# A change to a kernel

A Trainium2 kernel in raw Bass. Each change is traced through the code before it is run; then its result is given, and at the end why.

## The inputs

From the reference program:

~~~python
D_MODEL = 1024
BATCH = 1
SEQ = 512
DEPTH = 2
MEM_LEN = 256
D_FF = ((8 * D_MODEL // 3 + 255) // 256) * 256
D_MIX = D_MODEL
W_A = 3 * D_MIX // 8
W_B = 3 * D_MIX // 8
W_C = D_MIX - W_A - W_B
RG_BLOCK = 64
RG_HEADS = W_A // RG_BLOCK
RG_CONV_K = 4
RG_C = 8.0
GLA_HEADS = 4
GLA_DV = W_B // GLA_HEADS
GLA_DK = GLA_DV // 2
GLA_RANK = 16
GLA_TAU = 16.0
GLA_CHUNK = 64
CONV_K = 31
CONV_GROUPS = 4
XA_HEADS = 4
XA_HEAD_DIM = D_MODEL // XA_HEADS
ALPHA = (2.0 * DEPTH) ** 0.25
BETA = (8.0 * DEPTH) ** -0.25
EPS = 1e-5
SPLIT_SIZES = (W_A, W_A, GLA_HEADS * GLA_DK, GLA_HEADS * GLA_DK, W_B, W_B, GLA_RANK, 2 * W_C)
N_IN_COLS = 2 * W_A + 2 * GLA_HEADS * GLA_DK + 2 * W_B + GLA_RANK + 2 * W_C
kernel_name = "hybrid_rglru_gla_conformer_deepnorm"
~~~

The reference program's inputs, by name, type and shape:

~~~text
x: float32 [1, 512, 1024]
mem: float32 [1, 256, 1024]
ffn1_w_in: float32 [2, 1024, 5632]
ffn1_w_out: float32 [2, 2816, 1024]
ln1_g: float32 [2, 1024]
ln1_b: float32 [2, 1024]
mix_w_in: float32 [2, 1024, 2448]
rg_conv_w: float32 [2, 4, 384]
rg_conv_b: float32 [2, 384]
rg_w_r: float32 [2, 6, 64, 64]
rg_b_r: float32 [2, 384]
rg_w_i: float32 [2, 6, 64, 64]
rg_b_i: float32 [2, 384]
rg_lambda: float32 [2, 384]
gla_w_gate: float32 [2, 16, 192]
gla_b_gate: float32 [2, 192]
gla_norm_g: float32 [2, 96]
cv_dw_w: float32 [2, 31, 256]
cv_dw_b: float32 [2, 256]
cv_gn_g: float32 [2, 256]
cv_gn_b: float32 [2, 256]
mix_w_out: float32 [2, 1024, 1024]
ln2_g: float32 [2, 1024]
ln2_b: float32 [2, 1024]
xa_w_q: float32 [2, 1024, 1024]
xa_w_kv: float32 [2, 1024, 2048]
xa_w_o: float32 [2, 1024, 1024]
ln3_g: float32 [2, 1024]
ln3_b: float32 [2, 1024]
ffn2_w_in: float32 [2, 1024, 5632]
ffn2_w_out: float32 [2, 2816, 1024]
ln4_g: float32 [2, 1024]
ln4_b: float32 [2, 1024]
~~~

## The kernel

This version passes the check below. Parts that the changes do not touch are left out, as marked.

~~~python
import concourse.bass as bass
from concourse import mybir
from contextlib import ExitStack
F32 = mybir.dt.float32
F32R = mybir.dt.float32r
U32 = mybir.dt.uint32
ALU = mybir.AluOpType
ACT = mybir.ActivationFunctionType
AX = mybir.AxisListType
LAYERS = 2
SEQ = 512
D = 1024
MEM = 256
D_FF = 2816
P = 128
KT = D // P
FT = D_FF // P
TT = SEQ // P
ALPHA = (2.0 * LAYERS) ** 0.25
EPS = 1e-5
W_A, W_B, W_C = 384, 384, 256
AT, CT = W_A // P, W_C // P
RG_K, CONV_K = 4, 31
HEADS, DK, DV, RANK, CHUNK = 4, 48, 96, 16, 64
# ... lines 25 to 33 left out
S_IN = (0, 119)
S_OUT = (44, 163)
S_MIX, S_K, S_MIXOUT, S_V, S_Q, S_AO = 60, 79, 87, 95, 103, 111
SLOTS = 179
V_SLOT = 11
# ... lines 39 to 46 left out
def ring(layer, s):
    return (layer * SLOTS + s) % SPLIT
HALF = SEQ // 2
HALVES = (slice(0, HALF), slice(HALF, SEQ))
BY_HALVES = (True, False, True, True)
WHOLE = (KT - 1, KT, KT - 2, KT - 1)
# ... lines 53 to 57 left out
def z_count(layer, n, part):
    return layer * ZS + Z_BASE[n] + part + 1
def sum_count(layer, n, m):
# ... lines 61 to 66 stand in the diff
V_CW = 64
V_CB = V_CW + RG_K * AT
# ... lines 69 to 77 left out
NV = V_GB + CT
VECTOR_LOADS = 4 + HEADS
# ... lines 80 to 87 stand in the diff
             ("ya", 1, 1, ("g", 2)), ("ya", 2, 0, ("ya", 0))]
MIX_SLOT = {(k, i): n if n < V_SLOT else n + 2 for n, (k, i, _, _) in enumerate(MIX_STEPS)}
MIX_BANK = {(k, i): b for k, i, b, _ in MIX_STEPS}
# ... lines 91 to 94 left out
def pieces(s):
    if S_MIXOUT <= s < S_V:
        return 2 + HEADS
    if s - S_MIX == MIX_SLOT["k", 0]:
        return 3
# ... lines 100 to 106 stand in the diff
EV = {e: n + 1 for n, e in enumerate(EVAC)}
MIX_ORDER = [("r", 0), ("r", 1), ("r", 2), ("h", 0), ("h", 1), ("h", 2), ("h", 3),
             ("c", 0), ("c", 1)]
MIXED = [("r", 0), ("r", 1), ("r", 2), ("h", 0), ("h", 1), ("h", 2), ("c", 0), ("c", 1)]
# ... lines 111 to 113 left out
U_SPACE = 1088
SHIFT = U_SPACE + KT * MEM - 6 * SEQ
U_BANK = (6, 7, 4, 5)
def hybrid_decoder(nc, x_in, mem_in, consts_in, vecs_in, mats_in, w_in1, w_out1, w_in2, w_out2,
                   w_mix, w_v, w_mixout, w_kv, w_q, w_o, out):
    ctx = ExitStack()
    with ctx:
        def sb(name, shape, dt=F32):
            return ctx.enter_context(nc.sbuf_tensor(name, shape, dt))
# ... lines 123 to 130 stand in the diff
        work = sb("work", [P, 4, SEQ])
        consts = sb("consts", [P, NC_])
        vecs = sb("vecs", [P, NV])
        mats = sb("mats", [P, 1024])
        small = sb("small", [P, 48])
# ... lines 136 to 143 left out
        with ExitStack() as part:
            tmp = part.enter_context(nc.sbuf_tensor("tmp", [P, 2 * FT * SEQ], F32))
        def overlay(name, at, shape):
            with ExitStack() as part:
                part.enter_context(nc.sbuf_tensor("before_" + name, [P, at], F32))
                return part.enter_context(nc.sbuf_tensor(name, shape, F32R))
# ... lines 150 to 153 left out
        v_hi = overlay("v_hi", 18 * SEQ + SHIFT, [P, 2, D])[:, :, :]
        v_lo = overlay("v_lo", 22 * SEQ + SHIFT, [P, 2, D])[:, :, :]
        q_hi = overlay("q_hi", 26 * SEQ + SHIFT, [P, KT, SEQ])[:, :, :]
# ... lines 157 to 164 stand in the diff
        not_start = consts[:, C_START:C_START + SEQ]
        average = consts[:, C_AVG:C_AVG + 1].to_broadcast([P, P])
        def bank(b, rows=P, cols=SEQ):
            return psum[0:rows, b, 0:cols]
# ... lines 169 to 185 left out
        XA_W, U_W = SEQ + RG_K - 1, SEQ + CONV_K - 1
        u_pad = tmp[:, 0:CT * U_W].rearrange("p (t s) -> p t s", t=CT)
        xa_pad = tmp[:, U_SPACE:U_SPACE + AT * XA_W].rearrange("p (t s) -> p t s", t=AT)
# ... lines 189 to 205 left out
        SCORES = [tiles_of(37, 2), work[:, 0:2, :].rearrange("p t s -> p (t s)")]
# ... lines 207 to 222 left out
        vectors_loaded, mem_loaded = sem("vectors_loaded"), sem("mem_loaded")
# ... lines 224 to 226 left out
        slot_multiplied = sem("slot_multiplied")
        eps_set, block32_set = sem("eps_set"), sem("block32_set")
        x_hi_made = sem("x_hi_made")
        x_split = sem("x_split")
        gate_silu = sem("gate_silu")
        h_made = sem("h_made")
# ... lines 233 to 238 left out
        root_ready = sem("root_ready")
# ... lines 240 to 245 stand in the diff
        xc_ready = sem("xc_ready")
# ... lines 247 to 356 left out
        def _(pool):
            def split(layer, s):
                n = layer * SLOTS + s
                pool.wait_ge(w_hi_made, n + 1)
                width = slot_width(s)
                nc.gpsimd.tensor_tensor(w_lo[:, n % SPLIT, 0:width], raw[:, n % RAW, 0:width],
                                        w_hi[:, n % SPLIT, 0:width].bitcast(F32),
                                        ALU.subtract).then_inc(slot_split, 1)
            def split_first_x():
                for k in range(KT):
                    pool.wait_ge(x_hi_made, k + 1)
                    nc.gpsimd.tensor_tensor(act_lo[:, k, :], x[:, k, :],
                                            act_hi[:, k, :].bitcast(F32),
# ... lines 370 to 386 stand in the diff
            for layer in range(0, LAYERS):
                if layer == 0:
                    slots(layer, 0, 2)
# ... lines 390 to 398 stand in the diff
                    nc.gpsimd.tensor_tensor(act_lo[:, k, :], mixed_tile(k),
                                            act_hi[:, k, :].bitcast(F32),
# ... lines 401 to 407 stand in the diff
                nc.tensor.matmul(o, a_hi, b_hi, start=start, stop=False)
                nc.tensor.matmul(o, a_hi, b_lo, start=False, stop=False)
                return nc.tensor.matmul(o, a_lo, b_hi, start=False, stop=stop)
            def weight(r, u):
                return w_hi[:, r, u * P:(u + 1) * P], w_lo[:, r, u * P:(u + 1) * P]
# ... lines 413 to 416 left out
            def slot_ready(layer, s):
                pe.wait_ge(slot_split, layer * SLOTS + s + 1)
            def tile_of(layer, s, o, operand, n, start=True, stop=True, hi_arrived=None,
                        lo_arrived=None):
                r = ring(layer, s)
                hi_ready(layer, s)
                for k in range(n):
                    hi = weight(r, k)[0]
                    b_hi, b_lo = operand(k)
                    if hi_arrived:
                        hi_arrived(k)
                    nc.tensor.matmul(o, hi, b_hi, start=start and k == 0, stop=False)
                    if lo_arrived:
                        lo_arrived(k)
                    nc.tensor.matmul(o, hi, b_lo, start=False, stop=False)
                slot_ready(layer, s)
                for k in range(n):
                    last = nc.tensor.matmul(o, weight(r, k)[1], operand(k)[0],
                                            start=False, stop=stop and k == n - 1)
                last.then_inc(slot_multiplied, 1)
# ... lines 437 to 454 left out
            def first_pair(layer, s, n, hi_arrived, lo_arrived, act=act):
                slot_ready(layer, s)
                slot_ready(layer, s + 1)
                for k in range(n):
# ... lines 459 to 465 left out
                    for j in range(2):
                        last = nc.tensor.matmul(bank(j), weight(ring(layer, s + j), k)[0], b_lo,
                                                start=False, stop=k == n - 1)
                        if k == n - 1:
                            last.then_inc(slot_multiplied, 1)
            def x_arrived(layer, n):
                return (lambda k: pe.wait_ge(x_hi_made, x_count(layer, n, k)),
                        lambda k: pe.wait_ge(x_split, x_count(layer, n, k)))
# ... lines 474 to 550 stand in the diff
                                            start=start and source is sources[0],
# ... lines 552 to 559 left out
            def stats_rest(layer, n, h):
                cols = tokens_in(n, h)
                rest = range(WHOLE[n], KT) if BY_HALVES[n] else range(KT - 1, KT)
                part = rest[0] + len(rest) * (h + 1) - 1
                pe.wait_ge(z_added, z_count(layer, n, part))
                column_means(mean_of(n, h), [x[:, m, :] for m in rest], cols, False,
                             not BY_HALVES[n])
                pe.wait_ge(z_squared, z_count(layer, n, part))
                column_means(square_mean_of(n, h), [zsq(m) for m in rest], cols, False,
                             True).then_inc(stats_ready, 1)
            def ffn(layer, f, n):
# ... lines 571 to 587 stand in the diff
                    return lambda u: (h_hi[:, FT // 2 * r + u, :], h_lo[:, FT // 2 * r + u, :])
                for m in range(KT - 1):
                    if m >= 2:
# ... lines 591 to 597 stand in the diff
                        w, v = weight(ring(layer, s + r), u)[0], FT // 2 * r + u
                        nc.tensor.matmul(o, w, h_hi[:, v, cols], start=v == 0, stop=False)
                        nc.tensor.matmul(o, w, h_lo[:, v, cols], start=False, stop=False)
                def lo_passes(r, o, cols):
                    for u in range(FT // 2):
                        v = FT // 2 * r + u
                        last = nc.tensor.matmul(o, weight(ring(layer, s + r), u)[1], h_hi[:, v, cols],
                                                start=False, stop=v == FT - 1)
                    return last
                m = KT - 1
# ... lines 608 to 614 stand in the diff
                lo_passes(0, o, a)
                hi_ready(layer, s + 1)
# ... lines 617 to 623 stand in the diff
                hi_passes(0, 4, FT // 2, o, b)
                lo_passes(0, o, b).then_inc(slot_multiplied, 1)
                hi_passes(1, 0, FT // 2, o, b)
                stats_first(layer, n, 1)
                lo_passes(1, o, b).then_inc(slot_multiplied, 1)
# ... lines 629 to 635 left out
            def mixer(layer):
                E = layer * EVACS
                def project(kind, i):
# ... lines 639 to 647 stand in the diff
# ... lines 648 to 738 left out
                def memory_key(m):
                    if m == 0:
                        pe.wait_ge(mem_split, layer + 1)
                    if m < 2:
                        pe.wait_ge(evac, E + EV["ya", m + 1])
                    else:
# ... lines 745 to 753 stand in the diff
                recurrent_gates(1)
                project("k", 0)
# ... lines 756 to 907 left out
        def _(act):
            A = nc.scalar.activation
            def vec(c, rows=P):
                return vecs[0:rows, c:c + 1]
# ... lines 912 to 917 left out
            def w_hi_of(n):
                if n >= SPLIT:
                    act.wait_ge(slot_multiplied, n - SPLIT + 1)
                if n < TOTAL:
                    act.wait_ge(raw_loaded[n % RAW], raw_count(n))
                    width = slot_width(n % SLOTS)
                    A(w_hi[:, n % SPLIT, 0:width], raw[:, n % RAW, 0:width],
                      ACT.Copy).then_inc(w_hi_made, 1)
            def step(layer, s):
                w_hi_of(layer * SLOTS + s + SPLIT)
            w_hi_of(0)
            w_hi_of(1)
# ... lines 930 to 935 stand in the diff
                    act.wait_ge(z_summed, sum_count(layer, n, m - 2))
                A(zsq(m)[:, cols], x[:, m, cols], ACT.Square).then_inc(z_squared, 1)
            def root_table():
                A(small[:, 46:47], small[:, 47:48], ACT.Abs_reciprocal_sqrt)
            def silu_table():
                A(small[:, 46:47], small[:, 47:48], ACT.Silu)
            def square_of_mean(layer, n, h):
                act.wait_ge(stats_ready, group(layer, n, h))
                A(var[:, tokens_in(n, h)], mean_of(n, h), ACT.Square).then_inc(mean_squared, 1)
            def root(layer, n, h):
                act.wait_ge(var_ready, group(layer, n, h))
                A(first_root_of(n, h), var[:, tokens_in(n, h)],
                  ACT.Abs_reciprocal_sqrt).then_inc(root_ready, 1)
            def affine(layer, n, k, cols):
                act.wait_ge(y_centered, x_count(layer, n, k, 1 if cols.start else 0) - KT)
                c = V_LN + 16 * n + k
                return A(x[:, k, cols], x[:, k, cols], ACT.Identity, bias=vec(c + 8), scale=vec(c))
# ... lines 953 to 965 left out
            def scaled_by_halves(layer, n, next_s, square_b):
                square_of_mean(layer, n, 0)
                root(layer, n, 0)
                w_hi_of(next_s)
                scaled_pair(layer, n, 0, 0)
                scaled_pair(layer, n, 0, 2)
                square_b()
                w_hi_of(next_s + 1)
                square_of_mean(layer, n, 1)
                scaled_pair(layer, n, 0, 4)
                root(layer, n, 1)
                scaled_pair(layer, n, 0, 6)
# ... lines 978 to 992 stand in the diff
                s0 = layer * SLOTS + S_OUT[f]
                for m in range(KT - 1):
# ... lines 995 to 1003 stand in the diff
                    return lam[:, n * AT:(n + 1) * AT]
                if part == 0:
                    act.wait_ge(vectors_loaded, (layer + 1) * VECTOR_LOADS * 16)
# ... lines 1007 to 1015 left out
            def mixer(layer):
                def read(kind, i):
                    step(layer, S_MIX + MIX_SLOT[kind, i])
                    return bank(MIX_BANK[kind, i])
# ... lines 1020 to 1048 left out
                def memory_key(m):
                    step(layer, S_K + m)
                    A(k_st[:, m, :], bank((m + 1) % 2, P, MEM), ACT.Copy).then_inc(kv_read, 1)
                def hi(k):
                    kind, i = MIXED[k]
                    if kind == "r":
                        act.wait_ge(rg_mixed, layer * AT + i + 1)
# ... lines 1056 to 1064 stand in the diff
                A(KK[0], read("k", 0), ACT.Copy).then_inc(evac, 1)
# ... lines 1066 to 1143 left out
            def attention(layer):
# ... lines 1145 to 1198 left out
                root_table()
# ... lines 1200 to 1211 stand in the diff
                    "a p n -> (a p) n")).then_inc(vectors_loaded, 16)
                m = mats_in[bass.ds(layer, 1)].rearrange("a p n -> (a p) n")
                act.dma_start(mats[:, 0:2 * AT * P], m[:, 0:2 * AT * P]).then_inc(vectors_loaded, 16)
                act.dma_start(mats[0:DK, 2 * AT * P:],
                              m[0:DK, 2 * AT * P:]).then_inc(vectors_loaded, 16)
# ... lines 1217 to 1229 left out
        def _(dve):
# ... lines 1231 to 1238 left out
            for part in range(4):
                dve.wait_ge(x_loaded[part], 16)
            def vec(c, rows=P):
# ... lines 1242 to 1255 stand in the diff
                    dve.drain()
# ... lines 1257 to 1262 stand in the diff
            def variance(layer, n, h, eps):
# ... lines 1264 to 1266 left out
                V.tensor_scalar(v, v, 0.0, eps, ALU.max, ALU.add).then_inc(var_ready, 1)
            def scale(layer, n, h):
# ... lines 1269 to 1301 left out
            def norm_by_halves(layer, n, eps, added_b):
# ... lines 1303 to 1308 stand in the diff
                    centered_pair(n, h, 2)
                    scale(layer, n, h)
                    normed_pair(n, h, 0)
                    normed_pair(n, h, 2)
# ... lines 1313 to 1339 stand in the diff
                    return lam[:, n * AT:(n + 1) * AT]
# ... lines 1341 to 1362 left out
                V.tensor_scalar(l(12), l(9), -8.0, None, ALU.mult).then_inc(lam_ready, 1)
# ... lines 1364 to 1371 stand in the diff
                                    ALU.mult, ALU.add)
                    for j in range(RG_K - 1):
# ... lines 1374 to 1479 left out
                        gn_scaled, 1)
# ... lines 1481 to 1491 stand in the diff
                scanned(0)
# ... lines 1493 to 1596 left out
def kernel(**inputs):
# ... lines 1598 to 1601 left out
    L = LAYERS
# ... lines 1603 to 1614 left out
    xa, ya = m[:, :, 0:384], m[:, :, 384:768]
    q, k = m[:, :, 768:960], m[:, :, 960:1152]
    v, g, lrw = m[:, :, 1152:1536], m[:, :, 1536:1920], m[:, :, 1920:1936]
    ca, cg = m[:, :, 1936:2192], m[:, :, 2192:2448]
# ... lines 1619 to 1627 left out
    parts = {"xa": xa, "ya": ya, "k": pairs(k), "q": pairs(q), "g": gg, "ca": ca, "cg": cg}
# ... lines 1629 to 1633 left out
    for n, (kind, i) in enumerate(MIX_ORDER):
        rows, at = {"r": (P, i * P), "h": (DV, W_A + i * DV), "c": (P, W_A + W_B + i * P)}[kind]
# ... lines 1636 to 1643 left out
    vecs = np.zeros((L, P, NV), f32)
# ... lines 1645 to 1692 left out
~~~

## The check

Each version is built for the chip and then run in the instruction-level simulator with its race detector on. The run must end, and the outputs must be finite and agree with the reference within bounds. A version can fail by a data race, a semaphore race, a deadlock, NaN or inf, wrong values, a read of memory that it has not written, or a refusal by the build. The simulator fills memory that was never written with NaN and refuses most reads of bytes that still belong to an earlier tile.

## Change 1, to the kernel above

~~~diff
--- before.py
+++ after.py
@@ -61,6 +61,26 @@
     return layer * SUMS + SUM_BASE[n] + m + 1
 def group(layer, n, h):
     return layer * GROUPS + G_BASE[n] + h + 1
+ROW = SEQ + 2
+RAW_NORMS = (0, 2, 3)
+PART_BASE, PARTS = {0: 0, 2: 9, 3: 19}, 28
+def later(layer, n):
+    return n in RAW_NORMS and (layer, n) != (LAYERS - 1, 3)
+def raw_part(layer, n, k, h=0):
+    part = k if k < WHOLE[n] or h == 0 else KT + k - WHOLE[n]
+    return layer * PARTS + PART_BASE[n] + part + 1
+def raw_norm(layer, n):
+    return layer * len(RAW_NORMS) + RAW_NORMS.index(n)
+def norm_of(layer, f):
+    if f:
+        return layer, 2
+    return (layer - 1, 3) if layer else None
+def hidden_bank(layer, f, i, g):
+    return 2 * ((i + (1 if norm_of(layer, f) else 0)) % 2) + g
+def out_bank(layer, f, m, h=0):
+    if norm_of(layer, f):
+        return 1 if h else 2 + m % 2
+    return 3 if h else m % 2
 def x_count(layer, n, k, h=0):
     return KT + layer * XS + X_BASE[n] + h * KT + k + 1
 V_LN = 0
@@ -80,8 +100,8 @@
 C_ID, C_B64, C_MASK, C_START, C_AVG = 0, 128, 256, 384, 896
 C_ONE = C_O96 = C_START
 NC_ = 897
-MIX_STEPS = [("xa", 0, 0, None), ("xa", 1, 1, None), ("xa", 2, 0, ("xa", 0)),
-             ("cg", 0, 1, ("xa", 1)), ("ca", 0, 2, None), ("k", 0, 0, ("xa", 2)),
+MIX_STEPS = [("xa", 0, 0, None), ("xa", 1, 1, None), ("xa", 2, 0, None),
+             ("cg", 0, 1, None), ("ca", 0, 2, None), ("k", 0, 0, ("xa", 2)),
              ("k", 1, 1, ("cg", 0)), ("q", 0, 0, ("k", 0)), ("q", 1, 1, ("k", 1)),
              ("cg", 1, 0, ("q", 0)), ("ca", 1, 3, None), ("g", 0, 1, ("q", 1)),
              ("g", 1, 0, ("cg", 1)), ("g", 2, 1, ("g", 0)), ("ya", 0, 0, ("g", 1)),
@@ -100,7 +120,7 @@
     return HEADS if s - S_MIX in [MIX_SLOT["g", j] for j in range(DVT)] else 1
 def raw_count(n):
     return 16 * sum(pieces(i % SLOTS) for i in range(n % RAW, n + 1, RAW))
-EVAC = ([("xa", 0), ("xa", 1), ("xa", 2), ("cg", 0), ("k", 0), ("k", 1), ("q", 0), ("q", 1),
+EVAC = ([("xa", 2), ("cg", 0), ("k", 0), ("k", 1), ("q", 0), ("q", 1),
          ("cg", 1)] + [("v", t) for t in range(4)] +
         [("g", 0), ("g", 1), ("g", 2), ("ya", 0), ("ya", 1), ("ya", 2)])
 EVACS = len(EVAC)
@@ -123,8 +143,8 @@
         def sem(name):
             return ctx.enter_context(nc.semaphore(name))
         x = sb("x", [P, KT, SEQ])
-        act_hi = sb("act_hi", [P, KT, SEQ], F32R)
-        act_lo = sb("act_lo", [P, KT, SEQ], F32R)
+        acts_hi = sb("acts_hi", [P, KT, ROW], F32R)
+        acts_lo = sb("acts_lo", [P, KT, ROW], F32R)
         raw = sb("raw", [P, RAW, UNITS * P])
         w_hi = sb("w_hi", [P, SPLIT, UNITS * P], F32R)
         w_lo = sb("w_lo", [P, SPLIT, UNITS * P], F32R)
@@ -157,8 +177,19 @@
         q_lo = overlay("q_lo", 34 * SEQ + SHIFT, [P, KT, SEQ])[:, :, :]
         pT_hi = overlay("pT_hi", 4 * SEQ, [P, 2, SEQ])[:, :, :]
         pT_lo = overlay("pT_lo", 14 * SEQ + SHIFT, [P, 2, SEQ])[:, :, :]
+        z2_hi = overlay("z2_hi", 4 * SEQ, [P, KT, ROW])[:, :, :]
+        z2_lo = overlay("z2_lo", 4 * SEQ + KT * ROW, [P, KT, ROW])[:, :, :]
+        x0_hi = overlay("x0_hi", 28 * SEQ, [P, KT, SEQ])[:, :, :]
+        x0_lo = overlay("x0_lo", 36 * SEQ, [P, KT, SEQ])[:, :, :]
+        x3_hi = overlay("x3_hi", 6 * SEQ, [P, KT, SEQ])[:, :, :]
+        x3_lo = overlay("x3_lo", 14 * SEQ, [P, KT, SEQ])[:, :, :]
         region_end = ctx.enter_context(nc.sbuf_tensor("region", [P, 2 * FT * SEQ], F32))
         psum = ctx.enter_context(nc.psum_tensor("psum", [P, 8, SEQ], F32))
+        act_hi, act_lo = acts_hi[:, :, 0:SEQ], acts_lo[:, :, 0:SEQ]
+        RAW_Z = {0: (acts_hi, acts_lo), 2: (z2_hi, z2_lo), 3: (acts_hi, acts_lo)}
+        NORMED = {0: (x0_hi, x0_lo), 1: (act_hi, act_lo), 2: (act_hi, act_lo), 3: (x3_hi, x3_lo)}
+        sums = small[:, 0:4]
+        minus_sums = small[:, 4:6]
         ident = consts[:, C_ID:C_ID + P]
         block64 = consts[:, C_B64:C_B64 + P]
         score_mask = consts[:, C_MASK:C_MASK + P].bitcast(U32)
@@ -240,6 +271,10 @@
         half_done = sem("half_done")
         mean_squared = sem("mean_squared")
         y_centered = sem("y_centered")
+        raw_hi_made, raw_lo_made = sem("raw_hi_made"), sem("raw_lo_made")
+        raw_sums_read = sem("raw_sums_read")
+        raw_normed = sem("raw_normed")
+        x_returned = sem("x_returned")
         evac = sem("evac")
         lam_log, lam_q, lam_tanh, lam_ready = (sem("lam_log"), sem("lam_q"), sem("lam_tanh"),
                                                sem("lam_ready"))
@@ -370,17 +405,20 @@
                                             ALU.subtract).then_inc(x_split, 1)
             def split_x(layer, n, h, k):
                 cols = HALVES[h]
+                hi, lo = NORMED[n]
                 pool.wait_ge(x_hi_made, x_count(layer, n, k + 1, h))
-                nc.gpsimd.tensor_tensor(act_lo[:, k:k + 2, cols], x[:, k:k + 2, cols],
-                                        act_hi[:, k:k + 2, cols].bitcast(F32),
+                nc.gpsimd.tensor_tensor(lo[:, k:k + 2, cols], x[:, k:k + 2, cols],
+                                        hi[:, k:k + 2, cols].bitcast(F32),
                                         ALU.subtract).then_inc(x_split, 2)
             def after_norm(layer, s, x_layer, n):
                 split(layer, s)
-                split_x(x_layer, n, 0, 0)
                 split(layer, s + 1)
-                for h in range(2):
-                    for k in range(0 if h else 2, KT, 2):
-                        split_x(x_layer, n, h, k)
+                for k in range(0, KT, 2):
+                    split_x(x_layer, n, 0, k)
+                split(layer, s + 2)
+                for k in range(0, KT, 2):
+                    split_x(x_layer, n, 1, k)
+                split(layer, s + 3)
             def slots(layer, s0, s1):
                 for s in range(s0, s1):
                     split(layer, s)
@@ -390,9 +428,9 @@
                     split_first_x()
                 else:
                     after_norm(layer, 0, layer - 1, 3)
-                slots(layer, 2, S_MIX)
+                slots(layer, 4 if layer else 2, S_MIX)
                 after_norm(layer, S_MIX, layer, 0)
-                slots(layer, S_MIX + 2, S_K + 2)
+                slots(layer, S_MIX + 4, S_K + 2)
                 for k in range(AT):
                     split(layer, S_K + 2 + k)
                     pool.wait_ge(mixed_hi, layer * MIXT + k + 1)
@@ -401,7 +439,7 @@
                                             ALU.subtract).then_inc(mixed_split, 1)
                 slots(layer, S_K + 2 + AT, S_IN[1])
                 after_norm(layer, S_IN[1], layer, 2)
-                slots(layer, S_IN[1] + 2, SLOTS)
+                slots(layer, S_IN[1] + 4, SLOTS)
         @block.tensor
         def _(pe):
             def passes(o, a_hi, a_lo, b_hi, b_lo, start, stop):
@@ -474,77 +512,70 @@
             def first_x():
                 return (lambda k: pe.wait_ge(x_hi_made, k + 1),
                         lambda k: pe.wait_ge(x_split, k + 1))
-            def first_pair_by_halves(layer, s, x_layer, n):
-                def hi_by_hi(g, k, cols, start=False):
-                    nc.tensor.matmul(psum[:, g, cols], weight(ring(layer, s + g), k)[0],
-                                     act_hi[:, k, cols],
-                                     start=start, stop=False)
-                def lo_by_hi(g, k, cols):
-                    nc.tensor.matmul(psum[:, g, cols], weight(ring(layer, s + g), k)[1],
-                                     act_hi[:, k, cols],
-                                     start=False, stop=False)
-                def hi_by_lo(g, k, cols, stop=False):
-                    return nc.tensor.matmul(psum[:, g, cols], weight(ring(layer, s + g), k)[0],
-                                            act_lo[:, k, cols],
-                                            start=False, stop=stop)
-                def x_hi(h, k):
-                    pe.wait_ge(x_hi_made, x_count(x_layer, n, k + 1, h))
-                def x_lo(h, k):
-                    pe.wait_ge(x_split, x_count(x_layer, n, k + 1, h))
-                a, b = HALVES
+            def raw_pair(layer, s, x_layer, n):
+                z_hi, z_lo = RAW_Z[n]
+                def half(j, h, between=None):
+                    r = ring(layer, s + j)
+                    cols = slice(HALF, ROW) if h else HALVES[0]
+                    o = psum[:, 2 * j + h, 0:HALF + 2 * h]
+                    for k in range(KT):
+                        pe.wait_ge(raw_hi_made, raw_part(x_layer, n, k, h))
+                        nc.tensor.matmul(o, weight(r, k)[0], z_hi[:, k, cols],
+                                         start=k == 0, stop=False)
+                        nc.tensor.matmul(o, weight(r, k)[1], z_hi[:, k, cols],
+                                         start=False, stop=False)
+                        pe.wait_ge(raw_lo_made, raw_part(x_layer, n, k, h))
+                        last = nc.tensor.matmul(o, weight(r, k)[0], z_lo[:, k, cols],
+                                                start=False, stop=k == KT - 1)
+                        if between and k == 5:
+                            between()
+                    return last
+                slot_ready(layer, s)
+                half(0, 0, lambda: stats_rest(x_layer, n, 1))
+                half(0, 1).then_inc(slot_multiplied, 1)
+                slot_ready(layer, s + 1)
+                half(1, 0)
+                half(1, 1).then_inc(slot_multiplied, 1)
+            def pair_by_halves(layer, s, outs, x_layer, n):
+                x_hi, x_lo = NORMED[n]
+                def hi_by_hi(j, h):
+                    cols = HALVES[h]
+                    for k in range(KT):
+                        pe.wait_ge(x_hi_made, x_count(x_layer, n, k // 2 * 2 + 1, h))
+                        nc.tensor.matmul(outs[j][:, cols], weight(ring(layer, s + j), k)[0],
+                                         x_hi[:, k, cols], start=h == 0 and k == 0, stop=False)
+                def lo_by_hi(j, h):
+                    cols = HALVES[h]
+                    for k in range(KT):
+                        last = nc.tensor.matmul(outs[j][:, cols], weight(ring(layer, s + j), k)[1],
+                                                x_hi[:, k, cols], start=False,
+                                                stop=j == 1 and h == 1 and k == KT - 1)
+                    return last
+                def hi_by_lo(j, h):
+                    cols = HALVES[h]
+                    for k in range(KT):
+                        pe.wait_ge(x_split, x_count(x_layer, n, k // 2 * 2 + 1, h))
+                        last = nc.tensor.matmul(outs[j][:, cols], weight(ring(layer, s + j), k)[0],
+                                                x_lo[:, k, cols], start=False,
+                                                stop=j == 0 and h == 1 and k == KT - 1)
+                    return last
                 hi_ready(layer, s)
-                for k in range(0, 4, 2):
-                    x_hi(0, k)
-                    for u in range(k, k + 2):
-                        hi_by_hi(0, u, a, start=u == 0)
-                    slot_ready(layer, s)
-                    for u in range(k, k + 2):
-                        lo_by_hi(0, u, a)
-                stats_rest(x_layer, n, 1)
+                pe.wait_ge(raw_sums_read, 2 * raw_norm(x_layer, n) + 1)
+                hi_by_hi(0, 0)
+                hi_by_lo(0, 0)
+                slot_ready(layer, s)
+                lo_by_hi(0, 0)
+                hi_by_hi(0, 1)
+                lo_by_hi(0, 1)
                 hi_ready(layer, s + 1)
-                for k in range(4):
-                    hi_by_hi(1, k, a, start=k == 0)
-                for k in range(0, 4, 2):
-                    x_lo(0, k)
-                    for u in range(k, k + 2):
-                        hi_by_lo(0, u, a)
-                        hi_by_lo(1, u, a)
-                for k in range(4, KT, 2):
-                    x_hi(0, k)
-                    for u in range(k, k + 2):
-                        hi_by_hi(0, u, a)
-                        lo_by_hi(0, u, a)
-                        hi_by_hi(1, u, a)
+                hi_by_hi(1, 0)
+                hi_by_lo(1, 0)
+                hi_by_lo(0, 1).then_inc(slot_multiplied, 1)
+                hi_by_hi(1, 1)
+                hi_by_lo(1, 1)
                 slot_ready(layer, s + 1)
-                for k in range(KT):
-                    lo_by_hi(1, k, a)
-                for k in range(4, KT, 2):
-                    x_lo(0, k)
-                    for u in range(k, k + 2):
-                        hi_by_lo(0, u, a)
-                for k in range(0, KT, 2):
-                    x_hi(1, k)
-                    for u in range(k, k + 2):
-                        hi_by_hi(0, u, b)
-                        lo_by_hi(0, u, b)
-                        hi_by_hi(1, u, b)
-                    if k >= 4:
-                        for u in range(k, k + 2):
-                            hi_by_lo(1, u, a)
-                    if k:
-                        x_lo(1, k - 2)
-                        for u in range(k - 2, k):
-                            hi_by_lo(0, u, b)
-                for k in range(KT // 2):
-                    lo_by_hi(1, k, b)
-                x_lo(1, KT - 2)
-                hi_by_lo(0, KT - 2, b)
-                hi_by_lo(0, KT - 1, b, stop=True).then_inc(slot_multiplied, 1)
-                for k in range(KT // 2, KT):
-                    lo_by_hi(1, k, b)
-                for k in range(KT):
-                    last = hi_by_lo(1, k, b, stop=k == KT - 1)
-                last.then_inc(slot_multiplied, 1)
+                lo_by_hi(1, 0)
+                lo_by_hi(1, 1).then_inc(slot_multiplied, 1)
             def column_means(o, sources, cols, start, stop):
                 for source in sources:
                     last = nc.tensor.matmul(o, average, source[:, cols],
@@ -571,17 +602,27 @@
                 base = layer * (2 * FT) + f * FT
                 def pair(i):
                     s = S_IN[f] + 2 * i
-                    if i >= 2:
+                    outs = [bank(hidden_bank(layer, f, i, g)) for g in range(2)]
+                    if raw and i == 1:
+                        pair_by_halves(layer, s, outs, *raw)
+                        return
+                    if raw and i == 2:
+                        pe.wait_ge(raw_sums_read, 2 * raw_norm(*raw) + 2)
+                    elif i >= 2:
                         pe.wait_ge(gate_silu, base + i - 1)
                         pe.wait_ge(h_made, base + i - 1)
+                    if raw and not f and i == 3:
+                        pe.wait_ge(x_returned, 2 * layer)
+                    operand = normed if raw and not f and i == 2 else act
                     for g in range(2):
-                        tile_of(layer, s + g, bank(2 * (i % 2) + g), act, KT)
-                if f == 0 and layer == 0:
+                        tile_of(layer, s + g, outs[g], operand, KT)
+                def normed(k):
+                    return x3_hi[:, k, :], x3_lo[:, k, :]
+                raw = norm_of(layer, f)
+                if raw:
+                    raw_pair(layer, S_IN[f], *raw)
+                else:
                     first_pair(layer, S_IN[f], KT, *first_x())
-                elif f == 0:
-                    first_pair_by_halves(layer, S_IN[f], layer - 1, 3)
-                else:
-                    first_pair_by_halves(layer, S_IN[f], layer, 2)
                 for i in range(1, FT):
                     pair(i)
                 def hidden(r):
@@ -591,7 +632,8 @@
                         pe.wait_ge(z_added, z_count(layer, n, m - 2))
                     for r in range(2):
                         pe.wait_ge(h_split, base + (r + 1) * FT // 2)
-                        tile_of(layer, S_OUT[f] + 2 * m + r, bank(m % 2), hidden(r), FT // 2,
+                        tile_of(layer, S_OUT[f] + 2 * m + r, bank(out_bank(layer, f, m)),
+                                hidden(r), FT // 2,
                                 r == 0, r == 1)
                 def hi_passes(r, u0, u1, o, cols):
                     for u in range(u0, u1):
@@ -608,7 +650,7 @@
                 s = S_OUT[f] + 2 * m
                 a, b = HALVES
                 pe.wait_ge(z_added, z_count(layer, n, m - 2))
-                o = psum[:, m % 2, a]
+                o = psum[:, out_bank(layer, f, m), a]
                 hi_ready(layer, s)
                 hi_passes(0, 0, FT // 2, o, a)
                 slot_ready(layer, s)
@@ -617,7 +659,7 @@
                 hi_passes(1, 0, FT // 2, o, a)
                 slot_ready(layer, s + 1)
                 lo_passes(1, o, a).then_inc(half_done, 1)
-                o = psum[:, 3, b]
+                o = psum[:, out_bank(layer, f, m, 1), b]
                 hi_passes(0, 0, 4, o, b)
                 stats_first(layer, n, 0)
                 stats_rest(layer, n, 0)
@@ -639,9 +681,16 @@
                     free = BANK_FREE[kind, i]
                     if free:
                         pe.wait_ge(evac, E + EV[free])
-                    if kind == "ca":
+                    if (kind, i) == ("ca", 0):
+                        pe.wait_ge(raw_sums_read, 2 * raw_norm(layer, 0) + 2)
+                    if (kind, i) == ("ca", 1):
                         pe.wait_ge(xc_ready, layer * AT + AT)
-                    tile_of(layer, S_MIX + MIX_SLOT[kind, i], bank(MIX_BANK[kind, i]), act, KT)
+                    if (kind, i) == ("k", 0):
+                        pe.wait_ge(x_returned, 2 * layer + 1)
+                    tile_of(layer, S_MIX + MIX_SLOT[kind, i], bank(MIX_BANK[kind, i]),
+                            normed if (kind, i) == ("ca", 0) else act, KT)
+                def normed(k):
+                    return x0_hi[:, k, :], x0_lo[:, k, :]
                 def recurrent_gates(t):
                     pe.wait_ge(xc_ready, layer * AT + t + 1)
                     for g in range(2):
@@ -745,9 +794,8 @@
                         pe.wait_ge(kv_read, layer * 12 + m - 1)
                     tile_of(layer, S_K + m, bank((m + 1) % 2, P, MEM),
                             lambda k: (mem_hi[:, k, :], mem_lo[:, k, :]), KT)
-                first_pair_by_halves(layer, S_MIX, layer, 0)
-                project("xa", 2)
-                project("cg", 0)
+                raw_pair(layer, S_MIX, layer, 0)
+                pair_by_halves(layer, S_MIX + 2, [bank(0), bank(1)], layer, 0)
                 pe.wait_ge(vectors_loaded, (layer + 1) * VECTOR_LOADS * 16)
                 project("ca", 0)
                 recurrent_gates(0)
@@ -930,6 +978,14 @@
             for k in range(KT):
                 act.wait_ge(x_loaded[k // 2], 16)
                 A(act_hi[:, k, :], x[:, k, :], ACT.Copy).then_inc(x_hi_made, 1)
+            def raw_hi(layer, n, m, cols):
+                c = V_LN + 16 * n
+                z_hi = RAW_Z[n][0]
+                if m == 0:
+                    A(z_hi[:, :, SEQ:ROW],
+                      vecs[:, c:c + 2 * KT].rearrange("p (w k) -> p k w", w=2), ACT.Copy)
+                A(z_hi[:, m, cols], x[:, m, cols], ACT.Identity,
+                  scale=vec(c + m)).then_inc(raw_hi_made, 1)
             def square(layer, n, m, part, cols):
                 act.wait_ge(z_added, z_count(layer, n, part))
                 if m >= 2:
@@ -978,15 +1034,77 @@
                 for k in range(0, KT, 2):
                     scaled_pair(layer, n, 1, k)
                 silu_table()
+            def scaled_later(layer, n, next_s, square_b, to):
+                hi = NORMED[n][0]
+                def affines(h, k):
+                    affine(layer, n, k, HALVES[h])
+                    affine(layer, n, k + 1, HALVES[h])
+                def copied(h, k):
+                    cols = HALVES[h]
+                    A(hi[:, k:k + 2, cols], x[:, k:k + 2, cols], ACT.Copy).then_inc(x_hi_made, 2)
+                def sums_of(j):
+                    act.wait_ge(slot_multiplied, next_s + j + 1)
+                    o = to(j)
+                    A(sums[:, 2 * j:2 * j + 2], psum[:, 2 * j + 1, HALF:HALF + 2], ACT.Copy)
+                    A(o[:, HALVES[0]], psum[:, 2 * j, HALVES[0]], ACT.Copy)
+                    A(o[:, HALVES[1]], psum[:, 2 * j + 1, HALVES[0]],
+                      ACT.Copy).then_inc(raw_sums_read, 1)
+                square_of_mean(layer, n, 0)
+                root(layer, n, 0)
+                w_hi_of(next_s)
+                affines(0, 0)
+                affines(0, 2)
+                square_b()
+                w_hi_of(next_s + 1)
+                if n != 2:
+                    act.wait_ge(slot_multiplied, next_s)
+                act.drain()
+                copied(0, 0)
+                copied(0, 2)
+                square_of_mean(layer, n, 1)
+                affines(0, 4)
+                root(layer, n, 1)
+                affines(0, 6)
+                act.drain()
+                copied(0, 4)
+                copied(0, 6)
+                for k in range(0, KT, 2):
+                    affines(1, k)
+                    act.drain()
+                    copied(1, k)
+                    if k == 0:
+                        sums_of(0)
+                        w_hi_of(next_s + 2)
+                    if k == 4:
+                        w_hi_of(next_s + 3)
+                sums_of(1)
+                silu_table()
+            def returned(n, parts):
+                for part in parts:
+                    back, k = (act_hi, act_lo)[part // 4], part % 4 * 2
+                    last = A(back[:, k:k + 2, :], NORMED[n][part // 4][:, k:k + 2, :], ACT.Copy)
+                return last
             def ffn(layer, f, n):
                 base = layer * (2 * FT) + f * FT
                 s0 = layer * SLOTS + S_IN[f]
+                raw = norm_of(layer, f)
                 for i in range(FT):
+                    if raw and i == 0:
+                        act.wait_ge(raw_normed, raw_norm(*raw) + 1)
+                        A(work[:, 0, :], work[:, 0, :], ACT.Silu,
+                          bias=sums[:, 1:2]).then_inc(gate_silu, 1)
+                        continue
                     w_hi_of(s0 + 2 * i + SPLIT)
                     if i >= 2:
                         act.wait_ge(h_made, base + i - 1)
-                    A(work[:, i % 2, :], bank(2 * (i % 2)), ACT.Silu).then_inc(gate_silu, 1)
+                    if raw and not f and i == 1:
+                        act.wait_ge(x_split, x_count(*raw, KT - 1, 1))
+                        returned(3, range(0, 4))
+                    A(work[:, i % 2, :], bank(hidden_bank(layer, f, i, 0)),
+                      ACT.Silu).then_inc(gate_silu, 1)
                     w_hi_of(s0 + 2 * i + 1 + SPLIT)
+                    if raw and not f and i == 1:
+                        returned(3, range(4, 8)).then_inc(x_returned, 1)
                     if f == 0 and i in (4, 5):
                         decay_rates(layer, i - 4)
                 root_table()
@@ -995,9 +1113,22 @@
                     for r in range(2):
                         w_hi_of(s0 + 2 * m + r + SPLIT)
                     square(layer, n, m, m, slice(0, SEQ))
+                    if later(layer, n):
+                        raw_hi(layer, n, m, slice(0, SEQ))
                 square(layer, n, KT - 1, KT - 1, HALVES[0])
-                scaled_by_halves(layer, n, s0 + 16,
-                                 lambda: square(layer, n, KT - 1, KT, HALVES[1]))
+                if not later(layer, n):
+                    scaled_by_halves(layer, n, s0 + 16,
+                                     lambda: square(layer, n, KT - 1, KT, HALVES[1]))
+                    return
+                raw_hi(layer, n, KT - 1, HALVES[0])
+                def square_b():
+                    square(layer, n, KT - 1, KT, HALVES[1])
+                    raw_hi(layer, n, KT - 1, HALVES[1])
+                if f:
+                    scaled_later(layer, n, s0 + 16, square_b, lambda j: work[:, 3 * j, :])
+                else:
+                    scaled_later(layer, n, s0 + 16, square_b,
+                                 lambda j: xa_pad[:, j, RG_K - 1:])
             def decay_rates(layer, part):
                 lm = vecs[:, V_LAM:V_LAM + AT]
                 def l(n):
@@ -1056,9 +1187,12 @@
                     if kind == "h":
                         act.wait_ge(head_mixed, layer * DVT + i + 1)
                     A(act_hi[:, k, :], mixed_tile(k), ACT.Copy).then_inc(mixed_hi, 1)
-                for t in range(AT):
-                    A(xa_pad[:, t, RG_K - 1:], read("xa", t), ACT.Copy).then_inc(evac, 1)
+                act.wait_ge(x_split, x_count(layer, 0, KT - 1, 1))
+                returned(0, range(0, 4))
+                A(xa_pad[:, 2, RG_K - 1:], read("xa", 2), ACT.Copy).then_inc(evac, 1)
+                returned(0, range(4, 6))
                 A(CC[0], read("cg", 0), ACT.Sigmoid).then_inc(evac, 1)
+                returned(0, range(6, 8)).then_inc(x_returned, 1)
                 step(layer, S_MIX + MIX_SLOT["ca", 0])
                 rg_sigmoids(0)
                 rg_sigmoids(1)
@@ -1200,12 +1334,16 @@
                 for m in range(KT - 2):
                     step(layer, S_AO + m)
                     square(layer, 2, m, m, slice(0, SEQ))
-                square(layer, 2, KT - 2, KT - 2, HALVES[0])
-                square(layer, 2, KT - 1, KT - 1, HALVES[0])
+                    raw_hi(layer, 2, m, slice(0, SEQ))
+                for m in range(KT - 2, KT):
+                    square(layer, 2, m, m, HALVES[0])
+                    raw_hi(layer, 2, m, HALVES[0])
                 def square_b():
                     for i in range(2):
                         square(layer, 2, KT - 2 + i, KT + i, HALVES[1])
-                scaled_by_halves(layer, 2, layer * SLOTS + S_IN[1], square_b)
+                        raw_hi(layer, 2, KT - 2 + i, HALVES[1])
+                scaled_later(layer, 2, layer * SLOTS + S_IN[1], square_b,
+                             lambda j: work[:, 3 * j, :])
             for layer in range(0, LAYERS):
                 act.drain()
                 act.dma_start(vecs[:, :], vecs_in[bass.ds(layer, 1)].rearrange(
@@ -1242,14 +1380,27 @@
                 return vecs[0:rows, c:c + 1]
             def done(layer, s):
                 dve.wait_ge(slot_multiplied, layer * SLOTS + s + 1)
-            def residual(layer, n, s0, per_tile, alpha, between=None):
+            def raw_lo(layer, n, m, h, cols):
+                c = V_LN + 16 * n
+                z_hi, z_lo = RAW_Z[n]
+                dve.wait_ge(raw_hi_made, raw_part(layer, n, m, h))
+                if m == 0:
+                    V.tensor_tensor(z_lo[:, :, SEQ:ROW],
+                                    vecs[:, c:c + 2 * KT].rearrange("p (w k) -> p k w", w=2),
+                                    z_hi[:, :, SEQ:ROW].bitcast(F32), ALU.subtract)
+                V.scalar_tensor_tensor(z_lo[:, m, cols], x[:, m, cols], vec(c + m),
+                                       z_hi[:, m, cols].bitcast(F32), ALU.mult,
+                                       ALU.subtract).then_inc(raw_lo_made, 1)
+            def residual(layer, n, s0, per_tile, alpha, between=None, at=lambda m: m % 2):
                 dve.drain()
                 V.memset(work[:, 0:2, :], 0.0)
+                if later(layer, n):
+                    dve.wait_ge(vectors_loaded, (layer + 1) * VECTOR_LOADS * 16)
                 for m in range(WHOLE[n]):
                     if between and m in between:
                         between[m]()
                     done(layer, s0 + (m + 1) * per_tile - 1)
-                    V.scalar_tensor_tensor(x[:, m, :], x[:, m, :], alpha, bank(m % 2), ALU.mult,
+                    V.scalar_tensor_tensor(x[:, m, :], x[:, m, :], alpha, bank(at(m)), ALU.mult,
                                            ALU.add).then_inc(z_added, 1)
                     if m == KT - 1:
                         return
@@ -1257,6 +1408,8 @@
                     V.tensor_tensor(zsum, zsum, x[:, m, :], ALU.add)
                     dve.wait_ge(z_squared, z_count(layer, n, m))
                     V.tensor_tensor(zsqsum, zsqsum, zsq(m), ALU.add).then_inc(z_summed, 1)
+                    if later(layer, n):
+                        raw_lo(layer, n, m, 0, slice(0, SEQ))
             def half_added(m, b, cols, alpha):
                 V.scalar_tensor_tensor(x[:, m, cols], x[:, m, cols], alpha, psum[:, b, cols],
                                        ALU.mult, ALU.add).then_inc(z_added, 1)
@@ -1303,6 +1456,9 @@
                 for h in range(2):
                     if h:
                         added_b()
+                    if later(layer, n):
+                        for m in range(WHOLE[n], KT):
+                            raw_lo(layer, n, m, h, HALVES[h])
                     dve.wait_ge(mean_squared, group(layer, n, h))
                     variance(layer, n, h, eps)
                     centered_pair(n, h, 0)
@@ -1313,27 +1469,46 @@
                     for k in range(4, KT, 2):
                         centered_pair(n, h, k)
                         normed_pair(n, h, k)
+            def normed_sums(layer, n, j, to):
+                dve.wait_ge(raw_sums_read, 2 * raw_norm(layer, n) + j + 1)
+                t = to.rearrange("p (h s) -> p h s", h=2)
+                V.tensor_scalar(minus_sums[:, j:j + 1], sums[:, 2 * j:2 * j + 1], -1.0, None,
+                                ALU.mult)
+                dve.drain()
+                V.scalar_tensor_tensor(t, psum[:, 6:8, HALVES[0]], minus_sums[:, j:j + 1], t,
+                                       ALU.mult, ALU.add)
+                dve.drain()
+                return V.tensor_tensor(t, t, psum[:, 4:6, HALVES[0]], ALU.mult)
             def ffn(layer, f, n):
                 base = layer * (2 * FT) + f * FT
+                raw = norm_of(layer, f)
+                if raw:
+                    normed_sums(*raw, 0, work[:, 0, :]).then_inc(raw_normed, 1)
+                    normed_sums(*raw, 1, work[:, 3, :])
+                    dve.drain()
                 for i in range(FT):
                     h, hi, lo = work[:, 2 + i % 2, :], h_hi[:, i, :], h_lo[:, i, :]
                     done(layer, S_IN[f] + 2 * i + 1)
                     dve.wait_ge(gate_silu, base + i + 1)
-                    V.tensor_tensor(h, work[:, i % 2, :], bank(2 * (i % 2) + 1),
-                                    ALU.mult).then_inc(h_made, 1)
+                    if raw and i == 0:
+                        V.scalar_tensor_tensor(h, work[:, 3, :], sums[:, 3:4], work[:, 0, :],
+                                               ALU.add, ALU.mult).then_inc(h_made, 1)
+                    else:
+                        V.tensor_tensor(h, work[:, i % 2, :], bank(hidden_bank(layer, f, i, 1)),
+                                        ALU.mult).then_inc(h_made, 1)
                     dve.drain()
                     V.tensor_copy(hi, h)
                     dve.drain()
                     V.tensor_tensor(lo, h, hi.bitcast(F32), ALU.subtract).then_inc(h_split, 1)
                     if f == 0 and i == 5:
                         decay_rates(layer)
-                residual(layer, n, S_OUT[f], 2, 2 * ALPHA)
+                residual(layer, n, S_OUT[f], 2, 2 * ALPHA, at=lambda m: out_bank(layer, f, m))
                 m = KT - 1
                 dve.wait_ge(half_done, layer * HALF_TILES + HALF_BASE[n] + 1)
-                half_added(m, m % 2, HALVES[0], 2 * ALPHA)
+                half_added(m, out_bank(layer, f, m), HALVES[0], 2 * ALPHA)
                 def added_b():
                     done(layer, S_OUT[f] + 2 * KT - 1)
-                    half_added(m, 3, HALVES[1], 2 * ALPHA)
+                    half_added(m, out_bank(layer, f, m, 1), HALVES[1], 2 * ALPHA)
                 norm_by_halves(layer, n, 4 * EPS, added_b)
             def decay_rates(layer):
                 def l(n):
@@ -1364,8 +1539,9 @@
             def mixer(layer):
                 E = layer * EVACS
                 def short_conv(t):
-                    dve.wait_ge(evac, E + EV["xa", t])
                     total = bank(SHORT_BANK)
+                    if t == 2:
+                        dve.wait_ge(evac, E + EV["xa", t])
                     dve.drain()
                     V.tensor_scalar(total, xa_pad[:, t, RG_K - 1:],
                                     vec(V_CW + (RG_K - 1) * AT + t), vec(V_CB + t),
@@ -1481,11 +1657,19 @@
                 dve.wait_ge(vectors_loaded, (layer + 1) * VECTOR_LOADS * 16)
                 V.memset(xa_pad[:, :, 0:RG_K - 1], 0.0)
                 V.memset(u_pad[:, :, 0:CONV_K - 1], 0.0)
-                V.memset(SCORES[0], 0.0)
-                V.memset(SCORES[1], 0.0)
+                for t in range(2):
+                    to = xa_pad[:, t, RG_K - 1:]
+                    normed = normed_sums(layer, 0, t, to)
+                    if t == 0:
+                        normed.then_inc(raw_normed, 1)
+                    dve.drain()
+                    V.tensor_scalar(to, to, sums[:, 2 * t + 1:2 * t + 2], None, ALU.add)
                 for t in range(AT):
                     short_conv(t)
                 gated_input(0)
+                dve.wait_ge(x_returned, 2 * layer + 1)
+                V.memset(SCORES[0], 0.0)
+                V.memset(SCORES[1], 0.0)
                 taps(0, 0, 24)
                 for g in range(2):
                     decays(g)
~~~

### Trace

1. Hunks in order.
   - Helpers: `raw_part` (9+10+9 = 28 parts a layer), `raw_norm`, `norm_of`, `hidden_bank`, `out_bank`.
   - `MIX_STEPS` and `EVAC` lose ("xa",0) and ("xa",1).
   - `act_hi`/`act_lo` become 512-column views of 514-column `acts_hi`/`acts_lo`.
   - New overlays: `z2_*`, `x0_*`, `x3_*`. `sums` and `minus_sums` lie in `small[:, 0:6]`. Five semaphores are added.
   - Pool: `split_x` writes `NORMED`; `after_norm` takes four slots.
   - PE: `raw_pair` fills banks 0-3, then `pair_by_halves`; waits on `raw_sums_read` and `x_returned`.
   - ACT: `raw_hi`, `scaled_later`, `returned`.
   - DVE: `raw_lo`, `normed_sums`; the `SCORES` memsets move.

2. Algebra. `raw_pair` multiplies by gamma*z, with columns 512:514 holding gamma and beta. `normed_sums` forms (raw - mean*Wgamma)*root, and beta's sum comes as a Silu bias or an add. This matches the norm, given that banks 6-7 hold the mean and 4-5 the root. Those definitions are left out. Each instruction has one PSUM tensor input, which the Trainium skill's PSUM page allows.

3. SPLIT. After S_OUT, the loop with `s0 + 2 * m + r + SPLIT` is followed by `w_hi_of(s0 + 16)`. m=6, r=1 gives 13+SPLIT = 15, so SPLIT is 2. `w_hi_of(n)` thus waits for slot n-2.

4. Does the new start deadlock? ACT's `w_hi_of(next_s)` needs S_OUT+14, which PE finishes unaided. DVE's `raw_lo(7, h=0)` needs `raw_hi(KT-1, HALVES[0])`, issued before `scaled_later`. PE's `half(0,0)` at k=5 needs part 5, then `stats_rest(...,1)` needs `z_added` part 8 (n=0) or 9 (n=2). DVE gives those in `added_b`, and ACT's square comes in `square_b`. Only then does ACT wait for stats of half 1. No cycle appears.

5. Later slots. ACT's `sums_of(0)` waits for `half(0,1)`; `w_hi_of(next_s+2)` follows and Pool's `split(s+2)` can run. `w_hi_of(next_s+3)` waits for slot next_s+1, which needs only `split(s+1)`, issued before any `split_x`. PE then meets `hi_ready(s+1)` in `pair_by_halves` before `hi_by_lo(0,1)`, but that `w_hi` waits for the raw slot and for slot next_s+1, as above. The chain runs.

6. Counts. `raw_norm` is 0,1,2 in layer 0 and 3,4 in layer 1, and (1,3) is excluded by `later`. Each norm gives two `raw_sums_read` and one `raw_normed`. `x_returned` reaches 1 (mixer 0), 2 (FFN of layer 1), 3 (mixer 1), against waits `2 * layer + 1` and `2 * layer`: 1, 2, 3. `copied` gives 2 times 8 = 16 increments of `x_hi_made`, in the order of `x_count`.

7. Do the raw banks collide with the last output tile? Layer 0, f=0: m=7 uses bank 1, then bank 3. `half(0,1)` writes bank 1 only after `half(0,0)`, whose `stats_rest` waited for both adds. For f=1, banks 3 and 1 close by the same wait.

8. Hidden banks with a norm: i=1 uses 0,1 after `raw_sums_read` +1; i=2 uses 2,3 after +2; i=3 uses 0,1 after `gate_silu` and `h_made` 2. At the end i=20 lies in 2,3 and i=21 in 0,1. Output m=0 writes bank 2 after `hi_ready` of S_OUT; with SPLIT 2, that weight (44 = 2*21+2) is made at ACT's i=21, after Silu 20 read bank 2. Bank 3 waits for `h_split` base+22.

9. Accumulation flags. `start=h == 0 and k == 0` clears the bank's bits once, and half 1 then overwrites clear columns. The second half's first write therefore does not add stale data. In `raw_pair` each half has its own bank, 258 columns wide at most.

10. Overlays. `x0_hi` is 14336..18432 and `x0_lo` ends at 22528, the exact end of the region. Both overlap `h_lo`, read by PE's last tile; `act.wait_ge(slot_multiplied, next_s)` comes before `copied`. For n=2, `w_hi_of(next_s + 1)` carries the same wait, so `act_hi` is free too. `x3_*` is 3072..11264: `h_hi` reaches 3072 at i=6, long after i=2 read it, and `h_lo` starts at 11264. `z2_*` ends at 10272; `h_hi` reaches it only from i=4 on, and its first reader has finished by then.

11. `acts_*` while raw: `returned` overwrites it after `x_split` is full and after `sums_of(1)` waited for slot next_s+1. PE's next readers (i=3, or "k",0) wait for `x_returned`; i=2 and ("ca",0) read `NORMED` instead.

12. `work`. `sums_of(0)` writes `work[:, 0, :]` after `stats_first(…,1)` (PE order) and after DVE's first normed pair. ACT's Silu for i=0 waits for `raw_normed`; DVE waits for `gate_silu` and writes `work[:, 2]`. `work[:, 3]` is rewritten at i=1, after i=0 read it. Drains stand between dependent DVE instructions.

13. Same-engine ACT dependence: `affines` writes `x` and `copied` reads it; `act.drain()` stands between them on each path. `raw_hi`'s column write precedes the counted write on the same in-order engine. DVE's read of `vecs` for half 1 precedes `y_centered`, which ACT waits for before reloading `vecs`. ACT's own first read follows the wait in `decay_rates`.

14. The removed wait: ("ca",0) formerly waited for all `xc_ready` and now writes bank 2 after `raw_sums_read`. Would the short convolution use bank 2? `SHORT_BANK` is left out. ("ca",1) in bank 3 keeps the wait, which fits bank 3, but the printed lines do not settle it.

15. In the mixer, `SCORES[0]` (tile 37 up) would hit `x0_lo` if its tiles share that region; its memset now follows `x_returned`. `CC[0]` and the convolution outputs are written before PE surely finishes ("ca",0); their places are left out. PE's gates wait for `xc_ready`, which follows both `normed_sums`, so banks 4-7 stay quiet during those reads.

16. Space: growth is 2 * 8 * 2 * 4 = 128 bytes per partition; the total cannot be formed.

17. Weighing: no printed line gives a certain fault. The riskiest new access is PE's ("ca",0) write of bank 2 beside DVE's convolution; the printed `raw_sums_read` wait closes it only against the raw sums, and the rest hangs on an unseen constant. The main new overlay, `x0_*` over `h_lo`, is closed by `act.wait_ge(slot_multiplied, next_s)`. The forecast is a pass, with a data race as the alternative.

Verdict before the run: it passes the check (chance of passing: 70 in 100).

### Result

The version passed the check.

## Why change 1 passed

A near version failed with a data race:

~~~text
RaceCondition: Single-core race (core 0)
READ(x) without proper synchronization with prior op WRITE(x) which is Activation instruction #132, but this READ is only synchronized with Activation instructions through #130.
Prior Instruction I-14708 : ACT Activation wait:S[y_centered]>=1 out=[dt.float32@x_set:[[4096, 128], [1, 256]]] in=[dt.float32@x_set:[[4096, 128], [1, 256]], dt.float32@vecs_set+8:[[159, 128], [1, 1]], dt.float32@vecs_set:[[159, 128], [1, 1]], 0] func=ActivationFunctionType.Identity 
[cut]
~~~

From that version to this one (the hunks that bear on the fault; 4 others are left out):

~~~diff
--- before.py
+++ after.py
@@ -1057,4 +1059,5 @@
                 if n != 2:
                     act.wait_ge(slot_multiplied, next_s)
+                act.drain()
                 copied(0, 0)
                 copied(0, 2)
~~~

The place that the near version broke is inside ScalarE's own queue in `scaled_later`. `affines(0, 0)` and `affines(0, 2)` rewrite `x` in place, and `copied(0, 0)` and `copied(0, 2)` read those columns back to make the hi parts. The added `act.drain()` before those copies orders the pair. Later groups have a printed drain too.

In the hunk shown, the near version lacked only the first drain on this path; four other hunks are left out. The message names an Identity activation that waits for `y_centered` >= 1, writes the first 256 columns of `x`, and takes its bias from `vecs` + 8 and its scale from `vecs` + 0. With `V_LN` = 0, that is `affine` for layer 0, n = 0, k = 0, first half. It is #132, and the reader was covered only through #130. The reader is cut off; likely it is the Copy in `copied(0, 0)`. The wait `act.wait_ge(slot_multiplied, next_s)` follows TensorE and says nothing of ScalarE's own write.

The deciding rule is the checker's, from the message: a read needs a sync with the prior write. The message does not print the reader's engine; that the rule holds even on one engine is taken from the repair, which is a drain on ScalarE. The Trainium skill's VectorE page supports it: a ScalarE accumulator output used as the next op's scale was read stale without a semaphore. The overlays close separately: the wait at `next_s` frees `h_lo` before `x0_*` is written.

The trace in hindsight. The forecast was right. Step 13 decided it: it looked for the write of `x` by `affines` and the read by `copied`, and found `act.drain()` on each path, the very line missing from the near version.

The slot counts, SPLIT = 2, the `x_returned` values 1, 2, 3 and the overlay ends 22528, 11264 and 10272 recount correctly.

Steps 2, 10, 14 and 15 rested partly on left-out definitions: the statistics banks, the start of `h_hi`, `SHORT_BANK`, and the places of `SCORES[0]` and `CC[0]`. The pass shows no race or wrong value from them in the simulator; a chip was not run. Step 17 ranked the bank 2 write as riskiest and passed over the pair that actually raced in the near version.

To carry over. When a change splits an in-place ScalarE update and the copy that reads it into separate groups, check for a drain or semaphore wait on ScalarE's own write before every group of copies, the first included; a wait on another engine's progress that says nothing of ScalarE's own write does not supply it.
